# A change to a kernel

A Trainium2 kernel in raw Bass. Each change is traced through the code before it is run; then its result is given, and at the end why.

## The inputs

From the reference program:

~~~python
D_MODEL = 1024
BATCH = 1
SEQ = 256
DEPTH = 2
N_A = DEPTH // 2
N_B = DEPTH - N_A
M_HEADS = 4
M_DQK = 128
M_DV = D_MODEL // M_HEADS
M_CHUNK = 64
M_SPLITS = [M_HEADS * M_DQK, 2 * M_HEADS * M_DQK, 2 * M_HEADS * M_DQK + M_HEADS * M_DV,
            2 * M_HEADS * M_DQK + 2 * M_HEADS * M_DV, 2 * M_HEADS * M_DQK + 2 * M_HEADS * M_DV + M_HEADS]
M_IN = 2 * M_HEADS * M_DQK + 2 * M_HEADS * M_DV + 2 * M_HEADS
A_HEADS = 8
A_DH = D_MODEL // A_HEADS
ROT_DIM = A_DH // 4
ROPE_THETA = 500000.0
MOBA_BLOCK = 256
MOBA_TOPK = 3
Q_BLOCK = 128
D_FF = 2816
CONV_W = 3
EPS = 1e-6
D_CONV = 512
CONV_WIDTH = 31
N_HEADS = 8
D_HEAD_OUT = 64
D_ATTN = N_HEADS * D_HEAD_OUT
D_MIX = D_CONV + D_ATTN
Q_LORA = 256
KV_LORA = 128
N_IDX_HEADS = 8
D_IDX = 64
TOPK_MAX = 256
N_BUCKETS = 32
MAX_DISTANCE = 128
SPLIT_SIZES = (D_CONV, D_CONV, D_CONV, Q_LORA, KV_LORA, D_IDX, N_IDX_HEADS, D_ATTN)
D_IN_PROJ = sum(SPLIT_SIZES)
_drawn_inputs = setup_inputs
def setup_inputs(seed=0):
    out = dict(first_inputs(seed))
    for name, value in second_inputs(seed + 1).items():
        if name != "x":
            out[name + "_2"] = value
    return out
def setup_inputs(seed=0):
    import zlib
    import numpy as np
    out = dict(_drawn_inputs(seed))
    spreads = {}
    factors = {'kv_norm': 3.752,
     'k_norm': 4.663,
     'b_norm': 5.331,
     'b_q_norm': 4.8,
     'f_conv_b': 2.697,
     'conv_b_2': 3.037,
     'conv_ln_b_2': 4.277,
     'conv_ln_g_2': 2.87,
     'q_norm_g_2': 3.891,
     'kv_norm_g_2': 4.371,
     'g_post_2': 2.717}
    for name, (base, spread) in spreads.items():
        noise = np.random.default_rng([zlib.crc32(name.encode()), seed]).standard_normal(out[name].shape)
        drawn = base * np.exp(spread * noise) if base else spread * noise
        out[name] = __import__('jax').numpy.asarray(drawn.astype(out[name].dtype))
    for name, factor in factors.items():
        out[name] = (out[name] * factor).astype(out[name].dtype)
    return out
~~~

## The kernel

This version passes the check below. Parts that the changes do not touch are left out, as marked.

~~~python
from contextlib import ExitStack
import numpy as np
import concourse.bass as bass
from concourse import mybir
F32 = mybir.dt.float32
ALU = mybir.AluOpType
ACT = mybir.ActivationFunctionType
AX = mybir.AxisListType
P = 128
T = 256
TB = T // P
D = 1024
DC = D // P
EPS = 1e-6
M_HEADS, M_DQK, M_DV = 4, 128, 256
A_HEADS, A_DH = 8, 128
ROT = A_DH // 4
HALF = ROT // 2
D_FF = 2816
FF_STEPS = D_FF // 256
DEPTH = 2
# ... lines 22 to 27 stand in the diff
NEG = -1e30
CAUSAL = -3.0e38
PICKED = -3.4e38
RING = 8
DIAG = P + T
COLS = {}
# ... lines 34 to 39 left out
    COLS[_name] = (_n, _rows)
    _n += _rows
NCOL = -(-_n // P) * P
# ... lines 43 to 91 left out
def model(nc, I, out):
    with ExitStack() as ctx:
# ... lines 94 to 96 left out
        def S(name):
            if name not in sems:
                sems[name] = ctx.enter_context(nc.semaphore(name))
            return sems[name]
# ... lines 101 to 103 left out
        hT = sb("hT", [P, DC, T])
        xg = sb("xg", [P, DC, T])
        sq = sb("sq", [P, DC, T])
        consts = sb("consts", [P, NCONST])
        cols = sb("cols", [P, NCOL])
        ones = sb("ones", [P, T])
        ms = sb("ms", [P, 2 * T])
# ... lines 111 to 113 left out
        rcol = sb("rcol", [P, TB])
        sml = sb("sml", [P, 192])
        mod = sb("mod", [P, DEPTH, 24])
        cact = sb("cact", [P, 8])
        pb = [ctx.enter_context(nc.psum_tensor(f"bank{i}", [P, 512], F32)) for i in range(8)]
        def W(a, b):
            return work[:, a:b]
        def pc(name, w, at=0):
# ... lines 122 to 125 left out
        def three(ap, n):
            return ap.rearrange("p (a b) -> p a b", a=n)
        ident = pc("ident", P)
        rbc = rstd[:, 0:T]
        rbc2 = rbc.unsqueeze(1).broadcast_to([P, 2, T])
        m_q, m_k = three(W(0, 1024), 4), three(W(1024, 2048), 4)
        m_v = three(W(2048, 4096), TB)
        m_o = three(W(4096, 6144), DC)
# ... lines 134 to 152 left out
        f_acc = W(3072, 6144)
        f_act = three(W(6144, 7168), 2)
        f_t = [three(W(7168 + 512 * i, 7680 + 512 * i), 2) for i in range(2)]
        f_u = W(8192, 8192 + 4 * 258).rearrange("p (g c t) -> p g c t", g=2, c=2)
        f_sg = W(9300, 9812)
        sqf = sq[:, :, :].rearrange("p a b -> p (a b)")
        sc_sb = [sqf[:, DIAG * i:DIAG * (i + 1)] for i in range(2)]
# ... lines 160 to 192 left out
        b_yT = b_qT
        def cut(w, c, n=256):
# ... lines 195 to 229 left out
        def product(eng, n):
            eng.wait_ge(S("product"), n + 1)
        block = ctx.enter_context(nc.Block())
        @block.sync
        def _(sp):
# ... lines 235 to 239 left out
            def load_ffn(f, i, par, first):
                up = I["f_w_up"][f].rearrange("(k p) n -> p k n", p=P)
# ... lines 242 to 245 left out
                for j, c in enumerate((i * 256, D_FF + i * 256)):
                    sp.dma_start(fring[:, par, j, :].rearrange("p (k n) -> p k n", k=8),
                                 up[:, :, bass.ds(c, 256)]).then_inc(S(f"f_up{par}"), 16)
# ... lines 249 to 252 left out
            def load_ada(l, k):
                src = I["w_ada_2"][l].rearrange("(k p) n -> p k n", p=P)
                for half in range(2):
                    sp.wait_ge(S("ada_free"), 2 * (8 * l + k) + half + 1)
                    sp.dma_start(f_ada[:, half, :].unsqueeze(1),
                                 src[:, bass.ds(k, 1), 1536 * half:1536 * half + 1536])\
                        .then_inc(S(f"ada{half}"), 16)
# ... lines 260 to 297 left out
        def _(pool):
            nc.gpsimd.memset(ones[:, :], 1.0).then_inc(S("ones_set"), 1)
            nc.gpsimd.memset(m_gw[:, :, :], 0.0).then_inc(S("gw_zero"), 1)
            for l in range(DEPTH):
                for h in range(8):
                    n = 8 * l + h
                    pool.wait_ge(S("kmask_done"), l + 1)
# ... lines 305 to 311 stand in the diff
        def _(act):
            done = [0]
            def link(ins):
                done[0] = done[0] + 1
                ins.then_inc(S("act_step"), 1)
                return done[0]
            def after(n):
                act.wait_ge(S("act_step"), n)
            def root(nn, src, tmp, dst):
                act.wait_ge(S("ms_done"), nn + 1)
                if nn >= 1:
                    act.wait_ge(S("rstd_done"), nn)
                after(link(nc.scalar.activation(tmp, src, ACT.Ln)))
# ... lines 325 to 331 stand in the diff
            act.dma_start(x_rows[:, 1, :], I["x"][0, P:T, :]).then_inc(S("x_in"), 16)
# ... lines 333 to 337 left out
            for name, first, r, m in PIECES:
                src = I[name] if name in I else flat[name]
                if name in ("kv_norm", "k_norm"):
                    src = src.rearrange("(c p) -> c p", p=P)
                elif name == "conv_w_2":
                    src = src.rearrange("l j (c p) -> (l j c) p", p=P)
                elif name in I:
                    src = src.rearrange("l (c p) -> (l c) p", p=P)
                elif "conv_w" in name:
                    src = src.rearrange("j c p -> (j c) p")
# ... lines 348 to 353 left out
            act.dma_start(sml[0:4, 160:161], I["a_b_gates"][0, 0, :].unsqueeze(1)).then_inc(S("gb_in"), 16)
            act.dma_start(sml[32:36, 160:161], I["a_b_gates"][0, 1, :].unsqueeze(1)).then_inc(S("gb_in"), 16)
            act.dma_start(sml[0:BUCKETS, 161:169], I["rel_bias_2"]).then_inc(S("rb_in"), 16)
            act.dma_start(sml[:, 64:96], I["k_norm"][0:ROT].partition_broadcast(P)).then_inc(S("gbc_in"), 16)
            act.dma_start(sml[:, 96:128], I["b_q_norm"][0, 0:ROT].partition_broadcast(P)).then_inc(S("gbc_in"), 16)
            act.wait_ge(S("params_turned"), 2)
            nc.scalar.activation(cols[:, 0:512], pb[4][:, :], ACT.Copy).then_inc(S("cols_done"), 1)
# ... lines 361 to 373 left out
            for s in range(4):
# ... lines 375 to 377 left out
                for b in range(TB):
                    nc.scalar.activation(m_v[:, b, 256 * s:256 * s + 256], pb[(6 + s) % 8][:, 256 * b:256 * b + 256],
                                         ACT.Copy, scale=rcol[:, b:b + 1]).then_inc(S("m_v_out"), 1)
# ... lines 381 to 410 left out
            def ffn(f):
                def step(g, i, par):
                    act.wait_ge(S("u_ready"), g + 1)
                    act.wait_ge(S("act_ready"), g)
                    for v in range(2):
                        for c in range(2):
                            n = 22 * v + 2 * i + c
                            nc.scalar.activation(f_t[v][:, c, :], f_u[:, v, c, 0:T], ACT.Identity,
                                                 bias=col(f"f_conv_b{f}", n),
                                                 scale=col(f"f_conv_w{f}", n)).then_inc(S("tap0_done"), 1)
# ... lines 421 to 423 left out
                g0 = FF_STEPS * f
# ... lines 425 to 439 left out
            def rows_out(s):
                product(act, 16 + s)
                dst = (a_kt, a_qt, a_v)[s // 4]
                for b in range(TB):
                    c = 256 * (s % 4)
                    nc.scalar.activation(dst[:, b, c:c + 256], pb[banks[s]][:, 256 * b:256 * b + 256],
                                         ACT.Copy, scale=rcol[:, b:b + 1]).then_inc(S("tok_out"), 1)
            def head_squares(i):
# ... lines 448 to 452 left out
                src = (a_kt, a_qt)[i]
# ... lines 454 to 465 left out
            for i, dst in ((0, a_kT), (1, a_qT)):
                for m in range(4):
                    act.wait_ge(S("a_turned"), 4 * i + m + 1)
                    nc.scalar.activation(dst[:, 2 * m:2 * m + 2, :],
                                         three(pb[(5, 6, 7, 0, 1, 2, 3, 4)[4 * i + m]][:, :], 2),
                                         ACT.Copy, scale=sml[:, 128 + i:129 + i]).then_inc(S("turn_out"), 1)
            def attention(a, oT):
                for n in range(10):
                    if n < 8:
                        h = 8 * a + n
                        act.wait_ge(S("max_done"), h + 1)
# ... lines 477 to 483 stand in the diff
                        act.wait_ge(S("p_turned"), h + 1)
                        nc.scalar.activation(pt_sb[(n - 1) % 2], pb[2 + (n - 1) % 2][:, 0:DIAG], ACT.Copy)\
                            .then_inc(S("pt_out"), 1)
                    if n >= 2:
                        h = 8 * a + n - 2
                        act.wait_ge(S("o_done"), h + 1)
                        nc.scalar.activation(oT[:, n - 2, :], pb[4 + n % 2][:, 0:T], ACT.Copy)\
                            .then_inc(S("o_out"), 1)
# ... lines 492 to 495 left out
            for m in range(2):
                act.wait_ge(S("bias_turned"), m + 1)
# ... lines 498 to 505 stand in the diff
                root(nn, ms[:, 0:T], lny[:, 0:T], rstd[:, 0:T])
# ... lines 507 to 512 left out
                nc.scalar.activation(b_cq, bank, ACT.Copy).then_inc(S("cq_out"), 1)
                nc.scalar.activation(sq[:, 0:2, :], bank, ACT.Square).then_inc(S("cq_out"), 1)
                product(act, 33 + 16 * l)
                nc.scalar.activation(b_kv, pb[1][:, 0:T], ACT.Copy).then_inc(S("cq_out"), 1)
                nc.scalar.activation(sq[:, 2, :], pb[1][:, 0:T], ACT.Square).then_inc(S("cq_out"), 1)
                nc.scalar.activation(b_kidx, pb[1][:, T:2 * T], ACT.Copy).then_inc(S("cq_out"), 1)
                act.wait_ge(S("widx_done"), l + 1)
                nc.scalar.activation(widx_row[0:8, :], pb[2][0:8, 0:T], ACT.Copy).then_inc(S("cq_out"), 1)
# ... lines 521 to 526 left out
                nc.scalar.activation(b_kvt, three(pb[3][:, 0:T], 2), ACT.Copy).then_inc(S("kvt_out"), 1)
# ... lines 528 to 548 left out
                for c in range(CC):
# ... lines 550 to 552 left out
                    nc.scalar.activation(b_y[:, c, :], b_a[:, c, 0:T], ACT.Identity,
                                         bias=col("conv_b_2", 4 * l + c),
                                         scale=col("conv_w_2", 124 * l + c)).then_inc(S("conv0_done"), 1)
# ... lines 556 to 558 left out
                for c in range(CC):
                    act.wait_ge(S("z_done"), CC * l + c + 1)
                    nc.scalar.activation(b_z[:, c, :], b_z[:, c, :], ACT.Silu,
                                         bias=col("conv_ln_b_2", 4 * l + c)).then_inc(S("zs_done"), 1)
# ... lines 563 to 577 left out
        def _(pe):
            mm = nc.tensor.matmul
            def feat(n, bank, x, w=None, nk=DC, chunks=2, at=0, x_ready=None, last_of_slot=True):
                w = slot8(n) if w is None else w
                arrived(pe, n)
                for c in range(chunks):
                    for k in range(nk):
                        if c == 0 and x_ready is not None:
                            x_ready(k)
                        last = mm(bank[:, T * c:T * (c + 1)], w[:, k, at + P * c:at + P * (c + 1)], x[:, k, :],
                                  start=(k == 0), stop=(k == nk - 1))
                return last.then_inc(S("product"), 1) if last_of_slot else last
# ... lines 590 to 598 left out
            def ss(n, bank, src=None):
                pe.wait_ge(S("sum_done"), n + 1)
                mm(bank, ones[:, 0:P], sq[:, 0, :] if src is None else src, start=True, stop=True)\
                    .then_inc(S("ss_done"), 1)
# ... lines 603 to 606 left out
            def xg_ready(base):
# ... lines 608 to 635 left out
            pe.wait_ge(S("rstd_done"), 1)
# ... lines 637 to 673 left out
            m_scores(0)
            m_scores(1)
# ... lines 676 to 684 stand in the diff
                mm(pb[6][0:4, 0:T], sel, pt[:, 0:T], start=(h == 0), stop=False, skip_group_check=True)
                mm(pb[6][0:4, P:T], sel, pt[:, T:DIAG], start=False, stop=(h == 3), skip_group_check=True)
                if h >= 2:
                    pe.wait_ge(S("m_num_out"), 2 * (h - 1))
                for c in range(2):
                    o = T * c
                    at = M_DV * h + P * c
# ... lines 692 to 696 left out
                    m_scores(h + 2)
# ... lines 698 to 703 stand in the diff
            pe.wait_ge(S("m_num_out"), 8)
# ... lines 705 to 710 stand in the diff
                    if x_ready is None:
                        pe.wait_ge(S("u_ready"), g - 1)
                    pe.wait_ge(S(f"f_up{par}"), 32 * turn)
                    for j in range(2):
                        w = fring[:, par, j, :].rearrange("p (k n) -> p k n", k=8)
                        for c in range(2):
                            for k in range(DC):
                                if x_ready is not None and j == 0 and c == 0:
                                    x_ready(k)
                                last = mm(pb[4 + 2 * par + j][:, T * c:T * (c + 1)], w[:, k, P * c:P * (c + 1)],
                                          xg[:, k, :], start=(k == 0), stop=(k == DC - 1))
                    last.then_inc(S("up_done"), 1)
                def down(g, par, turn, first=False, end=False):
# ... lines 724 to 726 left out
                    for k in range(2):
                        for m in range(DC):
                            last = mm(pb[m // 2][:, T * (m % 2):T * (m % 2 + 1)], w[:, k, P * m:P * (m + 1)],
                                      f_act[:, par, T * k:T * (k + 1)],
                                      start=(first and k == 0 and m % 2 == 0), stop=(end and k == 1),
                                      skip_group_check=True)
# ... lines 733 to 745 stand in the diff
                        g = 2 * j + (g0 + s + 2)
                        up(g, (g0 + s) % 2, j + ((g0 + s) // 2 + 2))
                        down(g - 1, (g0 + s + 1) % 2, j + ((g0 + s - 1) // 2 + 2))
                g = g0 + FF_STEPS - 1
                up(g, g % 2, g // 2 + 1)
                down(g - 1, (g - 1) % 2, (g - 1) // 2 + 1)
# ... lines 752 to 771 stand in the diff
                            .then_inc(S("scores_done"), 1)
                    if 1 <= n < 9:
                        h = 8 * a + n - 1
                        pe.wait_ge(S("p_ready"), h + 1)
                        if n >= 3:
                            pe.wait_ge(S("pt_out"), h - 1)
                        bank = pb[2 + (n - 1) % 2]
                        for x in (0, P, 2 * P):
                            last = nc.tensor.transpose(bank[:, x:x + P], p_sb[(n - 1) % 2][:, x:x + P], ident)
                        last.then_inc(S("p_turned"), 1)
                    if n >= 2:
                        h = 8 * a + n - 2
                        pe.wait_ge(S("pt_out"), h + 1)
                        if n >= 4:
                            pe.wait_ge(S("o_out"), h - 1)
                        pt = pt_sb[n % 2]
                        bank = pb[4 + n % 2]
# ... lines 789 to 798 stand in the diff
            token(19, pb[3], xg)
            token(20, pb[4], a_xq, x_ready=lambda k: pe.wait_ge(S("xq_ready"), k + 1))
# ... lines 801 to 821 left out
            attention(0, a_qT, lambda h: a_kT[:, h, :], lambda b, h: a_v[:, b, A_DH * h:A_DH * (h + 1)])
            for m in range(4):
# ... lines 824 to 839 stand in the diff
                nn = 7 + 4 * l
                ns = 4 + 4 * l + l
                ss(ns, pb[7][:, 0:T])
                feat(n, pb[0], xg, x_ready=lambda k: pe.wait_ge(S("xs_done"), 8 * l + k + 1))
# ... lines 844 to 865 left out
                feat(n + 4, pb[2], b_cqn, w=w_qidx, nk=2, at=0, last_of_slot=False).then_inc(S("qi_proj"), 1)
# ... lines 867 to 905 left out
                for m in range(4):
                    feat(n + 12 + m, pb[m], y2,
                         x_ready=(lambda k: pe.wait_ge(S("y2_attn"), 2 * l + (k - 4) // 2 + 1) if k >= 4 else None)
                         if m == 0 else None)
# ... lines 910 to 916 stand in the diff
                        last = nc.tensor.transpose(pb[2 * b + half][:, P * c:P * (c + 1)],
                                                   hT[:, 4 * half + c, P * b:P * (b + 1)], ident)
                    last.then_inc(S("h_turned"), 1)
        @block.vector
        def _(dve):
            v = nc.vector
            done = [0, 0]
            def link(ins):
                ins.then_inc(S("dve_step"), 1)
                done[1] += 1
                return done[0] + done[1]
            def after(n):
                dve.wait_ge(S("dve_step"), n)
            def then(ins):
                after(link(ins))
            def mean_square(n, bank, dst, size):
                dve.wait_ge(S("ss_done"), n + 1)
                return v.tensor_scalar(dst, bank, 1.0 / size, EPS, ALU.mult, ALU.add)
            def newton(nn, a, y, t):
# ... lines 936 to 939 left out
                v.tensor_tensor(y, y, t, ALU.mult).then_inc(S("rstd_done"), 1)
                dve.wait_ge(S("rstd_done"), nn + 1)
            def fold(x, n, last):
                while n > 2:
                    n //= 2
                    then(v.tensor_tensor(x[:, 0:n, :], x[:, 0:n, :], x[:, n:2 * n, :], ALU.add))
# ... lines 946 to 973 stand in the diff
            dve.wait_ge(S("ms_done"), 1)
            newton(0, ms[:, 0:T], rbc, nwt[:, 0:T])
            for m in range(4):
                product(dve, m)
                dst = (m_q, m_k)[m // 2][:, 2 * (m % 2):2 * (m % 2) + 2, :]
# ... lines 979 to 990 left out
            v.tensor_copy(rcol[:, 1:2], pb[5][:, P:P + 1]).then_inc(S("rcol_done"), 1)
# ... lines 992 to 1000 left out
            v.tensor_copy(sml[:, 0:8], pb[5][:, 0:8]).then_inc(S("ccol_done"), 1)
            def m_decay(h):
# ... lines 1003 to 1005 left out
                src = pb[4 + h // 2][:, T * (h % 2):T * (h % 2 + 1)]
# ... lines 1007 to 1012 stand in the diff
                dve.wait_ge(S("m_exp"), 2 * h + 2)
# ... lines 1014 to 1016 left out
                v.tensor_tensor(m_pt[h % 2], pb[2 + h % 2][:, 0:DIAG], m_e[h % 2], ALU.mult)\
# ... lines 1018 to 1026 stand in the diff
            dve.wait_ge(S("m_sums"), 4)
            dve.wait_ge(S("floor_done"), 1)
# ... lines 1029 to 1035 left out
            v.tensor_scalar(rows[0:4, 5, :], r0, 1.0 / M_DV, EPS, ALU.mult, ALU.add).then_inc(S("ms_done"), 1)
            dve.wait_ge(S("guess_done"), 2)
            a, y, t = rows[0:4, 5, :], rows[0:4, 7, :], rows[0:4, 2, :]
            then(v.tensor_tensor(t, y, y, ALU.mult))
            then(v.tensor_tensor(t, t, a, ALU.mult))
# ... lines 1041 to 1046 stand in the diff
                x = m_num[:, 2 * h:2 * h + 2, :]
                src = pb[4 + h // 2][:, T * (h % 2):T * (h % 2 + 1)].unsqueeze(1).broadcast_to([P, 2, T])
                then(v.tensor_tensor(x, x, src, ALU.mult))
                dve.wait_ge(S("m_o_gate"), h + 1)
                product(dve, 11)
                for i in range(2):
                    c = 2 * h + i
# ... lines 1054 to 1067 stand in the diff
                    dve.wait_ge(S("up_done"), g + 1)
                    for q in range(2):
                        ins = v.tensor_tensor(f_u[:, q, :, 2:2 + T], three(pb[4 + 2 * par + q][:, :], 2), rbc2,
                                              ALU.mult)
                    ins.then_inc(S("u_ready"), 1)
                    dve.wait_ge(S("u_ready"), g + 1)
                    for tap in (1, 2):
                        marks = [] if tap == 1 else marks
                        new = []
                        for q in (1, 0):
                            for c in range(2):
# ... lines 1079 to 1083 left out
                                ins = v.scalar_tensor_tensor(f_t[q][:, c, :], f_u[:, q, c, tap:tap + T],
                                                             col(f"f_conv_w{f}", 44 * tap + n), f_t[q][:, c, :],
                                                             ALU.mult, ALU.add)
                                if tap == 2 and q == 1 and c == 1:
                                    ins.then_inc(S("gate_conv"), 1)
# ... lines 1089 to 1092 left out
                    if ada is not None:
                        for half in range(2):
                            dve.wait_ge(S(f"ada{half}"), ada + 16 * 8 * f)
                            acc = f_acc[:, 1536 * half:1536 * half + 1536]
                            k = cact[:, bass.ds(i - 2, 1)]
                            ins = v.scalar_tensor_tensor(acc, f_ada[:, half, :], k, acc, ALU.mult, ALU.add)
                            ins.then_inc(S("ada_free"), 1)
                            dve.wait_ge(S("ada_free"), ada_turn(g, half))
# ... lines 1101 to 1103 left out
                        dve.wait_ge(S("down_done"), g - 1)
                    v.tensor_tensor(f_act[:, par, :], f_sg, f_t[0].rearrange("p a b -> p (a b)"), ALU.mult)\
# ... lines 1106 to 1111 stand in the diff
                for i in (0, 1):
                    step(g0 + i, i, (g0 + i) % 2)
                start = done[1]
                with dve.Fori(0, 4) as j:
                    per = 2 * 7
                    done[0] = per * j
                    for s in range(2):
                        i = 2 * j + s + 2
                        step(g0 + i, i, (g0 + s) % 2, ada=16 * (2 * j + s + 1))
                    assert done[1] - start == per
                done[0], done[1] = 0, start + 4 * per
# ... lines 1123 to 1150 stand in the diff
            dve.wait_ge(S("gbc_in"), 32)
            for i, x in ((0, a_kt), (1, a_qt)):
# ... lines 1153 to 1156 left out
                v.tensor_scalar(sml[:, 0:16], sml[:, 0:16], 1.0 / A_DH, EPS, ALU.mult, ALU.add)\
                    .then_inc(S("ms_done"), 1)
                dve.wait_ge(S("ms_done"), nn + 1)
# ... lines 1160 to 1166 left out
                for b in range(TB):
# ... lines 1168 to 1172 left out
                    after(n)
                    v.tensor_tensor(x1, a_rot[0][:, b, :, :], a_rot[1][:, b, :, :], ALU.subtract)
# ... lines 1175 to 1195 stand in the diff
                        p, at = p_sb[(n - 1) % 2], 140 + 2 * ((n - 1) % 2)
                        then(v.reciprocal(sml[:, at + 4:at + 6], sml[:, at:at + 2]))
# ... lines 1198 to 1208 stand in the diff
                a = COLS["g_pre_2"][0] + 8 * l
                then(v.scalar_tensor_tensor(gp, mod[:, l, 8:16], 1.0, cols[:, a:a + 8], ALU.add, ALU.mult))
                a = COLS["g_post_2"][0] + 8 * l
                then(v.tensor_tensor(gq, mod[:, l, 16:24], cols[:, a:a + 8], ALU.mult))
                residual_norm(ns, nn)
# ... lines 1214 to 1219 stand in the diff
                v.memset(b_a[:, :, 0:TAPS - 1], 0.0)
                dve.wait_ge(S("cq_out"), 6 * l + 5)
                v.tensor_tensor(sq[:, 1, :], sq[:, 1, :], sq[:, 0, :], ALU.add).then_inc(S("sum_done"), 1)
                then(mean_square(ns + 1, pb[3][:, 0:T], ms[:, 0:T], 256))
                mean_square(ns + 1, pb[3][:, T:2 * T], ms[:, T:2 * T], 128).then_inc(S("ms_done"), 1)
                dve.wait_ge(S("ms_done"), nn + 2)
# ... lines 1226 to 1241 left out
                for r, heads in enumerate(IDX_ORDER):
# ... lines 1243 to 1246 left out
                    for i, h in enumerate(heads):
# ... lines 1248 to 1254 left out
                        ins = v.scalar_tensor_tensor(acc, relu[r % 2][:, wide * i:wide * (i + 1)],
# ... lines 1256 to 1258 left out
                        else:
                            ins.then_inc(S("relu_read"), 1)
# ... lines 1261 to 1269 left out
                v.tensor_tensor(kmask, kmask, pc("mask_ts", DIAG), ALU.add).then_inc(S("kmask_done"), 1)
# ... lines 1271 to 1283 left out
                v.tensor_tensor(sq[:, 0, :], sq[:, 0, :], sq[:, 1, :], ALU.add).then_inc(S("sum_done"), 1)
# ... lines 1285 to 1290 left out
                mean_square(ns + 3, pb[5][:, 0:T], ms[:, 0:T], D_CONV).then_inc(S("ms_done"), 1)
                dve.wait_ge(S("ms_done"), nn + 3)
# ... lines 1293 to 1298 left out
                for m in range(2):
                    x = y2[:, 2 * m:2 * m + 2, :]
                    ins = v.tensor_tensor(x, x, three(pb[m][:, :], 2), ALU.mult)
                ins.then_inc(S("y2_conv"), 1)
# ... lines 1303 to 1309 stand in the diff
                    v.tensor_tensor(x, x, three(pb[6 + m][:, :], 2), ALU.mult).then_inc(S("y2_attn"), 1)
                dve.wait_ge(S("out_cp"), 8 * l + 8)
                fold(sq, DC, "sum_done")
                mean_square(ns + 4, pb[4][:, 0:T], ms[:, 0:T], D).then_inc(S("ms_done"), 1)
                dve.wait_ge(S("ms_done"), nn + 4)
                newton(nn + 3, ms[:, 0:T], rbc, nwt[:, 0:T])
                marks = [link(v.scalar_tensor_tensor(b_yT[:, c, :], b_yT[:, c, :], gq[:, c:c + 1], rbc,
                                                     ALU.mult, ALU.mult)) for c in range(DC)]
# ... lines 1318 to 1325 stand in the diff
          "b_w_q", "b_q_norm", "b_w_o", "f_norm", "f_w_up", "f_conv_w", "f_conv_b", "f_w_down", "c_2",
# ... lines 1327 to 1344 left out
~~~

## The check

Each version is built for the chip and then run in the instruction-level simulator with its race detector on. The run must end, and the outputs must be finite and agree with the reference within bounds. A version can fail by a data race, a semaphore race, a deadlock, NaN or inf, wrong values, a read of memory that it has not written, or a refusal by the build. The simulator fills memory that was never written with NaN and refuses most reads of bytes that still belong to an earlier tile.

## Change 1, to the kernel above

~~~diff
--- before.py
+++ after.py
@@ -22,6 +22,7 @@
 D_CONV, TAPS = 512, 31
 CC = D_CONV // P
 IDX_HEADS, D_IDX = 8, 64
+KV_LORA = 128
 TOPK = 64
 IDX_ORDER = ((0, 2), (1, 3), (4, 6), (5, 7), (0, 2, 4, 6), (1, 3, 5, 7))
 BUCKETS, MAX_DISTANCE = 32, 128
@@ -305,7 +306,7 @@
                     if h == 0:
                         pool.wait_ge(S("bias_cp"), 8)
                     if n >= 2:
-                        pool.wait_ge(S("sc_read"), 8 + n - 1)
+                        pool.wait_ge(S("max_done"), 8 + n - 1)
                     nc.gpsimd.tensor_tensor(am[h % 2], biasT[:, h, :], kmask, ALU.add)\
                         .then_inc(S("am_done"), 1)
         @block.scalar
@@ -325,7 +326,7 @@
                 nc.scalar.activation(dst, tmp, ACT.Exp, scale=-0.5).then_inc(S("guess_done"), 1)
             def squares(k):
                 for half in range(2):
-                    act.wait_ge(S("h_ready"), k + 1)
+                    act.wait_ge(S("h_ready"), 2 * k + half + 1)
                     nc.scalar.activation(sq[:, 4 * half:4 * half + 4, :], hT[:, 4 * half:4 * half + 4, :],
                                          ACT.Square).then_inc(S("sq_done"), 1)
             act.dma_start(x_rows[:, 0, :], I["x"][0, 0:P, :]).then_inc(S("x_in"), 16)
@@ -477,7 +478,8 @@
                         for b, (x, y) in enumerate(((0, P), (P, DIAG))):
                             at = 136 + 2 * (n % 2) + b
                             nc.scalar.activation(p_sb[n % 2][:, x:y], sc_sb[n % 2][:, x:y], ACT.Exp,
-                                                 bias=sml[:, at:at + 1], accum_out=sml[:, at + 4:at + 5])\
+                                                 scale=-1.0, bias=sml[:, at:at + 1],
+                                                 accum_out=sml[:, at + 4:at + 5])\
                                 .then_inc(S("exp_done"), 1)
                     if 1 <= n < 9:
                         h = 8 * a + n - 1
@@ -498,8 +500,10 @@
                 for half in range(2):
                     src = three(pb[2 * m + half][:, :], 2)
                     dst = biasT[:, 4 * m + 2 * half:4 * m + 2 * half + 2, :]
-                    nc.scalar.activation(dst[:, :, 0:P], src[:, :, P:T], ACT.Copy).then_inc(S("bias_cp"), 1)
-                    nc.scalar.activation(dst[:, :, P:DIAG], src, ACT.Copy).then_inc(S("bias_cp"), 1)
+                    nc.scalar.activation(dst[:, :, 0:P], src[:, :, P:T], ACT.Copy, scale=KV_LORA ** 0.5)\
+                        .then_inc(S("bias_cp"), 1)
+                    nc.scalar.activation(dst[:, :, P:DIAG], src, ACT.Copy, scale=KV_LORA ** 0.5)\
+                        .then_inc(S("bias_cp"), 1)
             def layer(l):
                 nn = 7 + 4 * l
                 squares(4 + l)
@@ -676,9 +680,10 @@
             for h in range(M_HEADS):
                 if h == 0:
                     pe.wait_ge(S("m_v_out"), 8)
-                else:
-                    pe.wait_ge(S("m_o_scaled"), h)
-                feat(8 + h, pb[7], xg)
+                if h < 3:
+                    if h > 0:
+                        pe.wait_ge(S("m_o_scaled"), h)
+                    feat(8 + h, pb[7], xg)
                 pe.wait_ge(S("m_p"), h + 1)
                 pt = m_pt[h % 2]
                 sel = pc("head_col", 16)[:, 4 * h:4 * h + 4]
@@ -698,6 +703,8 @@
                 if h >= 1:
                     m_square_sum(h - 1)
             m_square_sum(3)
+            pe.wait_ge(S("m_o_scaled"), 3)
+            feat(11, pb[7], xg)
             pe.wait_ge(S("rstd_done"), 2)
             for h in range(4):
                 spread(h, rows[0:4, 7, :], "f_spread")
@@ -705,6 +712,13 @@
             for m in range(4):
                 feat(12 + m, pb[m], m_y,
                      x_ready=(lambda k: pe.wait_ge(S("m_y_done"), k // 2 + 1)) if m == 0 else None)
+            def turn_ada(f, m):
+                if m >= 4:
+                    pe.wait_ge(S("mod_red"), 6 * f + m - 3)
+                for c in range(4):
+                    last = nc.tensor.transpose(pb[4 + m % 4][:, P * c:P * (c + 1)],
+                                               f_acc[:, P * (4 * m + c):P * (4 * m + c + 1)], ident)
+                last.then_inc(S("ada_turned"), 1)
             def ffn(f, nth):
                 g0 = FF_STEPS * f
                 def up(g, par, turn, x_ready=None):
@@ -733,13 +747,8 @@
                     last.then_inc(S("down_done"), 1)
                 p = g0 % 2
                 up(g0, p, g0 // 2 + 1, x_ready=xg_ready(8 + 16 * f))
-                ss(nth, pb[6 - 2 * p][:, 0:T])
-                pe.wait_ge(S("rstd_done"), 3 + 4 * f)
-                if f == 0:
-                    up(1, 1, 1, x_ready=lambda k: None)
-                else:
-                    pe.wait_ge(S("u_ready"), g0 - 0)
-                    up(g0 + 1, 1 - p, (g0 + 1) // 2 + 1, x_ready=lambda k: None)
+                ss(nth, pb[0][:, 0:T])
+                up(g0 + 1, 1 - p, (g0 + 1) // 2 + 1, x_ready=lambda k: None)
                 down(g0, p, g0 // 2 + 1, first=True)
                 with pe.Fori(0, 4) as j:
                     for s in range(2):
@@ -752,20 +761,15 @@
                 down(g, g % 2, g // 2 + 1, end=True)
                 pe.wait_ge(S("u_ready"), g + 1)
                 pe.wait_ge(S("ada_free"), 2 + 16 * (f + 1))
-                for m in range(6):
-                    if m >= 4:
-                        pe.wait_ge(S("mod_red"), 6 * f + m - 3)
-                    for c in range(4):
-                        last = nc.tensor.transpose(pb[4 + m % 4][:, P * c:P * (c + 1)],
-                                                   f_acc[:, P * (4 * m + c):P * (4 * m + c + 1)], ident)
-                    last.then_inc(S("ada_turned"), 1)
+                for m in range(4):
+                    turn_ada(f, m)
             ffn(0, 1)
             def attention(a, q, k, v, between=None):
                 for n in range(10):
                     if n < 8:
                         h = 8 * a + n
                         if n >= 2:
-                            pe.wait_ge(S("sc_read"), h - 1)
+                            pe.wait_ge(S("max_done"), h - 1)
                         bank = pb[n % 2]
                         mm(bank[:, 0:P], q[:, n, 0:P], k(n)[:, 0:P], start=True, stop=True)
                         mm(bank[:, P:DIAG], q[:, n, P:T], k(n)[:, 0:T], start=True, stop=True)\
@@ -789,10 +793,13 @@
                         mm(bank[:, 0:T], v(0, n - 2), pt[:, 0:T], start=True, stop=False)
                         mm(bank[:, P:T], v(1, n - 2), pt[:, T:DIAG], start=False, stop=True)\
                             .then_inc(S("o_done"), 1)
-            pe.wait_ge(S("mod_red"), 6)
             token(16, pb[0], xg, x_ready=xg_ready(16))
+            pe.wait_ge(S("mod_red"), 4)
             ss(2, pb[7][:, 0:T])
             token(17, pb[1], xg)
+            turn_ada(0, 4)
+            turn_ada(0, 5)
+            pe.wait_ge(S("mod_red"), 6)
             pe.wait_ge(S("rstd_done"), 4)
             token_rstd(pb[7])
             token(18, pb[2], xg)
@@ -824,16 +831,17 @@
                 if m == 0:
                     pe.wait_ge(S("o_out"), 8)
                 feat(28 + m, pb[m], a_oT)
-            pe.wait_ge(S("h_ready"), 4)
             ffn(1, 3)
             pe.wait_ge(S("skew_in"), 16)
-            pe.wait_ge(S("h_ready"), 5)
-            pe.wait_ge(S("mod_red"), 12)
+            pe.wait_ge(S("h_ready"), 10)
             skew_f = skew.rearrange("p h t -> p (h t)")
             for m in range(4):
                 last = mm(pb[m][:, :], pc("flip", P), skew_f[:, 512 * m:512 * m + 512], start=True, stop=True)
                 if m % 2:
                     last.then_inc(S("bias_turned"), 1)
+            turn_ada(1, 4)
+            turn_ada(1, 5)
+            pe.wait_ge(S("mod_red"), 12)
             pe.wait_ge(S("bias_cp"), 8)
             def layer(l):
                 n = 32 + 16 * l
@@ -910,7 +918,7 @@
                 ss(ns + 4, pb[4][:, 0:T])
             for l in range(DEPTH):
                 layer(l)
-            pe.wait_ge(S("h_ready"), 7)
+            pe.wait_ge(S("h_ready"), 14)
             for b in range(TB):
                 for half in range(2):
                     for c in range(4):
@@ -946,28 +954,35 @@
                 v.tensor_tensor(x[:, 0, :], x[:, 0, :], x[:, 1, :], ALU.add).then_inc(S(last), 1)
             def gained(k, dst, name, sem, at=0):
                 for c in range(DC):
+                    if c % 4 == 0:
+                        dve.wait_ge(S("h_ready"), 2 * k + c // 4 + 1)
                     v.tensor_scalar(dst[:, c, :], hT[:, c, :], col(name, at + c), None, ALU.mult)\
                         .then_inc(S(sem), 1)
             def residual_norm(n, nn):
                 dve.wait_ge(S("sq_done"), 2 * (n if n < 4 else 4 + (n - 4) // 5) + 2)
                 fold(sq, DC, "sum_done")
-            def add_output(first):
+            def add_output(bank0=0):
+                for m in range(4):
+                    x = hT[:, 2 * m:2 * m + 2, :]
+                    ins = v.tensor_tensor(x, x, three(pb[bank0 + m][:, :], 2), ALU.add)
+                    if m % 2:
+                        ins.then_inc(S("h_ready"), 1)
+            def add_product(first):
                 for m in range(4):
                     product(dve, first + m)
                     x = hT[:, 2 * m:2 * m + 2, :]
-                    last = v.tensor_tensor(x, x, three(pb[m][:, :], 2), ALU.add)
-                    n = link(last)
-                after(n)
+                    ins = v.tensor_tensor(x, x, three(pb[m][:, :], 2), ALU.add)
+                    if m % 2:
+                        ins.then_inc(S("h_ready"), 1)
             dve.wait_ge(S("cols_done"), 2)
             for m in range(4):
                 dve.wait_ge(S("x_turned"), m + 1)
-                then(v.tensor_copy(hT[:, 2 * m:2 * m + 2, :], three(pb[m][:, :], 2)))
-            v.tensor_scalar(sml[:, 128:129], cols[:, COLS["k_norm"][0]:COLS["k_norm"][0] + 1], 1.0, None,
-                            ALU.mult).then_inc(S("h_ready"), 1)
-            v.tensor_scalar(sml[:, 129:130], cols[:, COLS["b_q_norm"][0]:COLS["b_q_norm"][0] + 1], 1.0, None,
-                            ALU.mult).then_inc(S("ada_free"), 2)
-            dve.wait_ge(S("ada_free"), 2)
-            then(v.memset(sml[0:ROT, 128:130], 1.0))
+                ins = v.tensor_copy(hT[:, 2 * m:2 * m + 2, :], three(pb[m][:, :], 2))
+                if m % 2:
+                    ins.then_inc(S("h_ready"), 1)
+            then(v.tensor_copy(sml[:, 128:129], cols[:, COLS["k_norm"][0]:COLS["k_norm"][0] + 1]))
+            then(v.tensor_copy(sml[:, 129:130], cols[:, COLS["b_q_norm"][0]:COLS["b_q_norm"][0] + 1]))
+            v.memset(sml[0:ROT, 128:130], 1.0).then_inc(S("ada_free"), 2)
             gained(0, xg, "a_norm", "xg_ready")
             residual_norm(0, 0)
             mean_square(0, pb[5][:, 0:T], ms[:, 0:T], D).then_inc(S("ms_done"), 1)
@@ -1007,6 +1022,10 @@
                 e = m_e[h % 2]
                 v.tensor_tensor(e[:, 0:T], src, pc("mask_st", T), ALU.add)
                 v.tensor_tensor(e[:, T:DIAG], src[:, P:T], pc("mask_st", P), ALU.add).then_inc(S("m_tmp"), 1)
+            def m_output_gate(h):
+                product(dve, 8 + h)
+                v.tensor_tensor(m_o[:, 2 * h:2 * h + 2, :], three(pb[7][:, :], 2), rbc2, ALU.mult)\
+                    .then_inc(S("m_o_scaled"), 1)
             m_decay(0)
             m_decay(1)
             for h in range(M_HEADS):
@@ -1018,9 +1037,8 @@
                     .then_inc(S("m_p"), 1)
                 if h < 2:
                     m_decay(h + 2)
-                product(dve, 8 + h)
-                v.tensor_tensor(m_o[:, 2 * h:2 * h + 2, :], three(pb[7][:, :], 2), rbc2, ALU.mult)\
-                    .then_inc(S("m_o_scaled"), 1)
+                if h < 3:
+                    m_output_gate(h)
                 dve.wait_ge(S("m_num_out"), 2 * h + 2)
                 x = m_sqn[:, 2 * (h % 2):2 * (h % 2) + 2, :]
                 v.tensor_tensor(x[:, 0, :], x[:, 0, :], x[:, 1, :], ALU.add).then_inc(S("m_sqs"), 1)
@@ -1041,6 +1059,7 @@
             then(v.tensor_scalar(t, t, -0.5, 1.5, ALU.mult, ALU.add))
             then(v.tensor_tensor(t, t, r1, ALU.mult))
             v.tensor_tensor(y, y, t, ALU.mult).then_inc(S("rstd_done"), 1)
+            m_output_gate(3)
             for h in range(M_HEADS):
                 dve.wait_ge(S("f_spread"), h // 2 + 1)
                 dve.wait_ge(S("m_num_out"), 8)
@@ -1054,14 +1073,12 @@
                     ins = v.scalar_tensor_tensor(m_y[:, c, :], m_num[:, c, :], col("a_h_norm", c), m_o[:, c, :],
                                                  ALU.mult, ALU.mult)
                 ins.then_inc(S("m_y_done"), 1)
-            add_output(12)
+            add_product(12)
             def ffn(f, nth, nn):
-                v.memset(f_u[:, :, :, 0:2], 0.0).then_inc(S("h_ready"), 1)
-                dve.wait_ge(S("h_ready"), 2 * f + 2)
-                gained(1, xg, "f_norm", "xg_ready", at=8 * f)
+                gained(2 * f + 1, xg, "f_norm", "xg_ready", at=8 * f)
                 residual_norm(nth, nn)
                 g0 = FF_STEPS * f
-                mean_square(nth, pb[6 - 2 * (g0 % 2)][:, 0:T], ms[:, 0:T], D).then_inc(S("ms_done"), 1)
+                mean_square(nth, pb[0][:, 0:T], ms[:, 0:T], D).then_inc(S("ms_done"), 1)
                 dve.wait_ge(S("ms_done"), nn + 1)
                 newton(nn, ms[:, 0:T], rbc, nwt[:, 0:T])
                 def step(g, i, par, ada=None):
@@ -1106,6 +1123,7 @@
                         .then_inc(S("act_ready"), 1)
                 def ada_turn(g, half):
                     return 2 + 16 * f + 2 * (g - g0 - 2) + half + 1
+                then(v.memset(f_u[:, :, :, 0:2], 0.0))
                 then(v.memset(f_acc, 0.0))
                 if f == 0:
                     dve.wait_ge(S("cact_done"), 1)
@@ -1123,28 +1141,27 @@
                 i = FF_STEPS - 1
                 step(g0 + i, i, (g0 + i) % 2)
                 dve.wait_ge(S("down_done"), g0 + FF_STEPS)
-                for m in range(4):
-                    x = hT[:, 2 * m:2 * m + 2, :]
-                    n = link(v.tensor_tensor(x, x, three(pb[m][:, :], 2), ALU.add))
-                after(n)
-            def modulation(l):
-                for m in range(6):
+                add_output()
+            def modulation(l, m0, m1):
+                for m in range(m0, m1):
                     dve.wait_ge(S("ada_turned"), 6 * l + m + 1)
                     v.tensor_reduce(mod[:, l, 4 * m:4 * m + 4],
                                     pb[4 + m % 4][:, :].rearrange("p (c k) -> p c k", c=4), AX.X, ALU.add)\
                         .then_inc(S("mod_red"), 1)
+                if m1 < 6:
+                    return
                 dve.wait_ge(S("mod_red"), 6 * l + 6)
                 a = COLS["b_ada_2"][0] + 24 * l
                 then(v.tensor_tensor(mod[:, l, :], mod[:, l, :], cols[:, a:a + 24], ALU.add))
             ffn(0, 1, 2)
-            v.tensor_scalar(rcol[:, 0:1], rcol[:, 0:1], 1.0, None, ALU.mult).then_inc(S("h_ready"), 1)
             gained(2, xg, "kv_norm", "xg_ready")
             gained(2, a_xq, "b_norm", "xq_ready")
             residual_norm(2, 3)
-            modulation(0)
+            modulation(0, 0, 4)
             mean_square(2, pb[7][:, 0:T], ms[:, 0:T], D).then_inc(S("ms_done"), 1)
             dve.wait_ge(S("ms_done"), 4)
             newton(3, ms[:, 0:T], rbc, nwt[:, 0:T])
+            modulation(0, 4, 6)
             dve.wait_ge(S("rcol_turned"), 2)
             v.tensor_copy(rcol[:, 0:1], pb[7][:, 0:1])
             v.tensor_copy(rcol[:, 1:2], pb[7][:, P:P + 1]).then_inc(S("rcol_done"), 1)
@@ -1175,21 +1192,19 @@
                     n = v.tensor_tensor(x2, a_rot[2][:, b, :, :], a_rot[3][:, b, :, :], ALU.add)
                     if b == TB - 1:
                         n.then_inc(S("rot_done"), 1)
-            def attention(a, scale, added):
+            def attention(a, scale, added, between=None):
                 for n in range(9):
                     if n < 8:
                         h = 8 * a + n
                         dve.wait_ge(S("scores_done"), h + 1)
                         if n >= 2:
                             dve.wait_ge(S("exp_done"), 2 * (h - 1))
-                        x = sc_sb[n % 2]
-                        v.scalar_tensor_tensor(x, pb[n % 2][:, 0:DIAG], scale, added(n), ALU.mult, ALU.add)\
-                            .then_inc(S("sc_read"), 1)
-                        dve.wait_ge(S("sc_read"), h + 1)
-                        at = 136 + 2 * (n % 2)
-                        v.tensor_reduce(sml[:, at:at + 1], x[:, 0:P], AX.X, ALU.max, negate=True)
-                        v.tensor_reduce(sml[:, at + 1:at + 2], x[:, P:DIAG], AX.X, ALU.max, negate=True)\
-                            .then_inc(S("max_done"), 1)
+                        x, extra, at = sc_sb[n % 2], added(n), 136 + 2 * (n % 2)
+                        for b, (lo, hi) in enumerate(((0, P), (P, DIAG))):
+                            ins = v.tensor_tensor_reduce(x[:, lo:hi], pb[n % 2][:, lo:hi], extra[:, lo:hi],
+                                                         -scale, 3.4e38, ALU.add, ALU.min,
+                                                         sml[:, at + b:at + b + 1])
+                        ins.then_inc(S("max_done"), 1)
                     if n >= 1:
                         h = 8 * a + n - 1
                         dve.wait_ge(S("exp_done"), 2 * (h + 1))
@@ -1198,11 +1213,12 @@
                         v.tensor_scalar(p[:, 0:P], p[:, 0:P], sml[:, at + 4:at + 5], None, ALU.mult)
                         v.tensor_scalar(p[:, P:DIAG], p[:, P:DIAG], sml[:, at + 5:at + 6], None, ALU.mult)\
                             .then_inc(S("p_ready"), 1)
+                    if between is not None:
+                        between(n)
             attention(0, A_DH ** -0.5, lambda n: pc("mask_ts", DIAG))
-            add_output(28)
+            add_product(28)
             ffn(1, 3, 6)
-            v.tensor_scalar(rcol[:, 0:1], rcol[:, 0:1], 1.0, None, ALU.mult).then_inc(S("h_ready"), 1)
-            modulation(1)
+            modulation(1, 0, 6)
             def layer(l):
                 n, nn, ns = 32 + 16 * l, 7 + 4 * l, 4 + 5 * l
                 gp, gq = sml[:, 148:156], sml[:, 172:180]
@@ -1214,6 +1230,7 @@
                 mean_square(ns, pb[7][:, 0:T], ms[:, 0:T], D).then_inc(S("ms_done"), 1)
                 dve.wait_ge(S("ms_done"), nn + 1)
                 newton(nn, ms[:, 0:T], rbc, nwt[:, 0:T])
+                dve.wait_ge(S("h_ready"), 10 + 2 * l)
                 for k in range(DC):
                     v.scalar_tensor_tensor(xg[:, k, :], hT[:, k, :], gp[:, k:k + 1], rbc, ALU.mult, ALU.mult)\
                         .then_inc(S("xn_done"), 1)
@@ -1303,7 +1320,7 @@
                 def masked(h):
                     dve.wait_ge(S("am_done"), 8 * l + h + 1)
                     return am[h % 2]
-                attention(1 + l, 128 ** -0.5, masked)
+                attention(1 + l, KV_LORA ** -0.5, masked)
                 for m in range(2):
                     dve.wait_ge(S("uv_done"), 2 * l + m + 1)
                     x = y2[:, 4 + 2 * m:6 + 2 * m, :]
@@ -1318,8 +1335,7 @@
                 for half in range(2):
                     after(marks[4 * half + 3])
                     x = hT[:, 4 * half:4 * half + 4, :]
-                    ins = v.tensor_tensor(x, x, b_yT[:, 4 * half:4 * half + 4, :], ALU.add)
-                ins.then_inc(S("h_ready"), 1)
+                    v.tensor_tensor(x, x, b_yT[:, 4 * half:4 * half + 4, :], ALU.add).then_inc(S("h_ready"), 1)
             for l in range(DEPTH):
                 layer(l)
 INPUTS = ["x", "a_norm", "a_w_in", "a_b_gates", "a_h_norm", "a_w_out", "kv_norm", "w_kv", "k_norm", "b_norm",
~~~

### Trace

**Step 1. The hunks in order.**
- `KV_LORA = 128` is added.
- Pool's guard on `am` moves from `sc_read` to `max_done`.
- `squares` waits for `h_ready` at 2k+half+1.
- The attention Exp gets `scale=-1.0`. The `biasT` copies get `KV_LORA ** 0.5`.
- PE defers `feat(11, pb[7])` until after `m_square_sum(3)`.
- `turn_ada(f, m)` is split out (`f_acc`, banks 4 to 7).
- FFN: `ss` moves to `pb[0]`; the `rstd_done` and `u_ready` waits before `up(g0+1)` go; only four turns stay in `ffn`.
- Score banks are guarded by `max_done`.
- Turns 4 and 5 go after token 17 (f=0) and after the flip matmuls (f=1). PE waits use `h_ready` 10 and 14.
- DVE: `gained`, `add_output`, `add_product`, setup and layer ends count `h_ready` in halves. The `f_u` memset moves.
- `m_output_gate(3)` comes after the normaliser chain. `modulation` is ranged.
- Scores use `tensor_tensor_reduce`. `mean_square` reads `pb[0]`.

**Step 2. Does the new `h_ready` count fit every printed wait?** Setup adds 2 (m=1, m=3). `add_product(12)` makes 4, `add_output` of ffn 0 makes 6, `add_product(28)` makes 8, ffn 1 makes 10, and the layers make 12 and 14. `squares(0)` waits 1 and 2, while `squares(4)` waits 9 and 10 and `squares(5)` 11 and 12. `gained(2 * f + 1, ...)` waits 3, 4 for f=0 and 7, 8 for f=1; `gained(2)` waits 5, 6. PE waits 10 before the flip matmuls and 14 at the end. DVE waits `10 + 2 * l`. All totals agree. The increment at m=1 covers chunks 0 to 3, since DVE is a strict FIFO and the m=0 op precedes it. The removed increments (the `f_u` memset, the dummy `rcol` ops) have no printed waiter left. Lines 260 to 297 are left out, so a stale wait there cannot be judged.

**Step 3. Can `squares` now overwrite `sq` while it is still read?** For k=3, half 0 writes `sq[:, 0:4, :]` after `h_ready` 7. The earlier users include `sc_sb` scores, which DVE wrote before `add_product(28)` and ACT itself read, and the first `p_sb` buffer, which PE's transposes read before the `p_turned` that ACT awaited. For the FFNs, PE's `ss` read of `sq[:, 0, :]` precedes `ss_done`, which `mean_square` awaits before any later `h_ready`. Ordered.

**Step 4. Setup.** `sml[:, 128:129]` and `[129:130]` are copied with `then`, then `v.memset(sml[0:ROT, 128:130], 1.0).then_inc(S("ada_free"), 2)`. The write-after-write has its wait. `load_ada` at k=0 needs 1 and 2, and gets 2. ACT reads these scalars much later, behind many DVE semaphores.

**Step 5. The deferred gate product.** PE runs `feat(8)`, `feat(9)`, `feat(10)` in the loop; at h=3 it goes straight to `m_p` 4. After `m_square_sum(3)` it waits `m_o_scaled` 3 and writes `pb[7]`, so the earlier contents have been read. Then it waits `rstd_done` 2. DVE raises that before `m_output_gate(3)`, and the gate waits for product 12, already issued by PE. No PE/DVE cycle. ACT must not wait for `m_o_scaled` 4 before `m_num_out` 8, the floor or the guess; those lines (381 to 410) are left out. DVE asks for `m_o_gate` only after the gate. `xg` is next rewritten after DVE has passed product 11. The product numbering stays 8, 9, 10, 11, 12.

**Step 6. FFN start, f=0.** g0=0, p=0: `up(0)` fills banks 4 and 5 behind `xg_ready`. The DVE reads of the spreads in 4 and 5 precede that. `ss` writes `pb[0]` after `sum_done`, hence after DVE added bank 0 to `hT`. `up(1, par 1)` fills banks 6 and 7. The old wait protected `pb[6 - 2 * p]`, which held the mean square; that is no longer there. Bank 7's last reader was gate 3, before `xg_ready`.
Does `down(0)`, which starts on `pb[0]`, overrun `mean_square`? It consumes `f_act`, which DVE writes in step 0, after `mean_square`. The wait itself is in lines 724 to 726, left out, but the unchanged read of `f_act` already depends on it.

**Step 7. FFN start, f=1.** g0=11, p=1: `up(11)` uses banks 6 and 7, turn 6; `up(12)` uses banks 4 and 5, turn 12//2+1=7, the seventh even load. `u_ready` 11 was awaited at the end of ffn 0. Banks 4 and 5 held attention outputs, and PE waited `o_out` 8. Bank 0's DVE read precedes `sum_done`. The waits removed guarded nothing else visible.

**Step 8. The `f_u` memset.** It now follows `newton`, with `then`, before step g0. ACT reads columns 0 and 1 only after `u_ready`, raised later by DVE. Written before read.

**Step 9. Turns at f=0.** In `ffn`, turns 0 to 3 follow `u_ready` 11 and `ada_free` 18. DVE reduces four: `mod_red` 4. PE waits that before `ss(2, pb[7])`, whose `sum_done` was raised before the reductions. `turn_ada(0,4)` waits 1 and `turn_ada(0,5)` waits 2: banks 4 and 5, free. DVE does `newton(3)`, then `modulation(0, 4, 6)`, reaching 6; PE waits 6, then `rstd_done` 4. `token(20, pb[4])` comes later. No cycle.
Does anything overwrite `W(5120, 6144)` first? `a_xq` was already written before `mod_red` 1, on which the old turn 4 depended, so it cannot overlap in the passing code. ACT's `rows_out` scales by `rcol`, which comes from `token_rstd`, later on PE.

**Step 10. Turns at f=1.** `turn_ada(1,4)` waits 7, `turn_ada(1,5)` waits 8; DVE's `modulation(1, 0, 6)` supplies them and ends at 12. The flip matmuls use banks 0 to 3 and `h_ready` 10 covers DVE's reads. `bias_turned` now comes before turns 4 and 5, so ACT may write `biasT` while PE still reads `W(5120, 6144)`. Do they overlap? The definition of `biasT` is in the omitted lines; this stays an open risk, not a finding. The `mod_red` 12 wait still precedes `layer`, so bank 7 is free for `ss`.

**Step 11. Attention arithmetic.** The new op writes −scale·(s+extra) and takes the minimum, so `sml` holds −max. Exp computes exp(−1·x + bias) = exp(score − max). The bias was multiplied by √128, and 128^−0.5 cancels it. The −1e30 masks shrink by 0.088 and still give 0; 3.4e38 fits fp32. One PSUM input and one SBUF input is legal on VectorE.

**Step 12. Attention ordering.** For score bank n≥2, `max_done` h−1 means head h−2 was read. Pool at n=2 waits 9: heads 0 to 8 reduced, so `am[0]` is free. At n=8 it waits 15, at n=15 it waits 22; head index 8+n−2 is done each time. `sc_sb` and the `sml` column are reused after `exp_done` 2(h−1). The two halves write disjoint bytes, and the increment sits on the second.

**Step 13. Weighing.** No printed line gives a fault. The riskiest new access is turns 4 and 5 reading `f_acc` late. At f=0, `pe.wait_ge(S("mod_red"), 6)` before `token_rstd` closes it. At f=1 the aliasing of `biasT` is unseen, as are stale `h_ready` waits and ACT's gate order. The forecast is a pass, with a data race as the main alternative.

Verdict before the run: it passes the check (chance of passing: 72 in 100).

### Result

The version passed the check.

## Why change 1 passed

A near version deadlocked:

~~~text
DeadlockException: Deadlock detected!
simulate(): machine quiescent with 36 timeline(s) still parked — deadlock:
  core 0 I-1042: parked on SemWait { wait: SyncWait { sync_type: semaphore, id: 177, ant_name: Some("bias_turned"), wait_mode: sem_ge_imm, wait_value: Some(1), wait_reg: None }, receive_overhead_ns: 8 }
  core 0 I-2881: parked on SemWait { wait: SyncWait { sync_type: semaphore, id: 216, ant_name: Some("mod_red"), wait_mode: sem_ge_imm, wait_value: Some(12), wait_reg: None }, receive_overhead_ns: 29 }
[cut]
~~~

From that version to this one:

~~~diff
--- before.py
+++ after.py
@@ -834,6 +834,5 @@
             ffn(1, 3)
             pe.wait_ge(S("skew_in"), 16)
-            pe.wait_ge(S("h_ready"), 5)
-            pe.wait_ge(S("mod_red"), 12)
+            pe.wait_ge(S("h_ready"), 10)
             skew_f = skew.rearrange("p h t -> p (h t)")
             for m in range(4):
@@ -841,4 +840,7 @@
                 if m % 2:
                     last.then_inc(S("bias_turned"), 1)
+            turn_ada(1, 4)
+            turn_ada(1, 5)
+            pe.wait_ge(S("mod_red"), 12)
             pe.wait_ge(S("bias_cp"), 8)
             def layer(l):
@@ -1229,4 +1231,5 @@
                 dve.wait_ge(S("ms_done"), nn + 1)
                 newton(nn, ms[:, 0:T], rbc, nwt[:, 0:T])
+                dve.wait_ge(S("h_ready"), 10 + 2 * l)
                 for k in range(DC):
                     v.scalar_tensor_tensor(xg[:, k, :], hT[:, k, :], gp[:, k:k + 1], rbc, ALU.mult, ALU.mult)\
@@ -1333,6 +1336,5 @@
                     after(marks[4 * half + 3])
                     x = hT[:, 4 * half:4 * half + 4, :]
-                    ins = v.tensor_tensor(x, x, b_yT[:, 4 * half:4 * half + 4, :], ALU.add)
-                ins.then_inc(S("h_ready"), 1)
+                    v.tensor_tensor(x, x, b_yT[:, 4 * half:4 * half + 4, :], ALU.add).then_inc(S("h_ready"), 1)
             for l in range(DEPTH):
                 layer(l)
~~~

The easiest place to break was the hand-over of turns 4 and 5 of the second FFN. `ffn` now turns only four blocks (`for m in range(4)`), so someone else must produce the last two. DVE runs `modulation(1, 0, 6)`, which waits for `ada_turned` up to 6·1+5+1 = 12. The kernel stays live because PE issues `turn_ada(1, 4)` and `turn_ada(1, 5)` before `pe.wait_ge(S("mod_red"), 12)`. These turns need `mod_red` 7 and 8, which DVE can supply after the first four turns.

The near version had neither call and kept `mod_red` 12 in front of the flip matmuls. There `ada_turned` stops at 6+4 = 10, so DVE stops at `mod_red` 10 waiting for 11. PE is parked on 12 and never issues the flip matmuls. ACT is parked on `bias_turned` 1. The message prints exactly these two values; DVE's own wait on `ada_turned` falls in its cut part and is likely. The counts come from the code, the parked waits from the message.

`pb[4]` and `pb[5]` are free for these turns by the `mod_red` waits inside `turn_ada`.

On a chip. No chip run of this version is shown, and a pass in the simulator leaves that open.

The trace in hindsight. The forecast was right. Step 10 decided it: it counts the waits 7 and 8 and the end value 12. Step 2 takes the m=1 increment to cover the m=0 op from queue order. Step 11 rests on a guess at what `tensor_tensor_reduce` computes from its arguments. The omitted lines carried the doubts on `biasT` against the late read of `f_acc` (step 10), a stale `h_ready` wait on the sync queue (step 2) and ACT's order around gate 3, the last of the four (step 5). The pass settles these for the simulator only.

To carry over. When a loop of producers is cut short and its tail moved to call sites, check at every call site that the missing increments are issued before the first wait for the full count on that same queue.
